# Per-layer semaphore set of the expert mixture, written out as explicit attributes

A Trainium2 kernel in raw Bass, reviewed for correctness before it was run.

## The reference

~~~python
import math
import jax, jax.numpy as jnp
from jax import lax
import numpy as np
D_MODEL = 1024
BATCH = 1
SEQ = 128
DEPTH = 2
DEC_BATCH = 1
DEC_SEQ = 256
PAST_LEN = 128
GRID_W = 64
D_CONV = D_MODEL // 4
D_HYENA = D_MODEL // 4
D_ATTN = D_MODEL - D_CONV - D_HYENA
DIFF_DK = 64
N_HEADS = D_ATTN // (2 * DIFF_DK)
DIFF_DV = 2 * DIFF_DK
IN_COLS = 2 * D_CONV + 3 * D_HYENA + 3 * D_ATTN
CONV_WIDTH = 31
SHORT_WIDTH = 3
HYENA_ORDER = 2
HYENA_EMB = 17
HYENA_BANDS = (HYENA_EMB - 1) // 2
HYENA_HIDDEN = 64
HYENA_MIN_DECAY = math.log(1e-2) / 1.5
HYENA_MAX_DECAY = math.log(1e-2) / 0.3
N_EXPERTS = 64
TOP_K = 8
N_GROUPS = 8
TOPK_GROUPS = 4
GROUP_SCORE_TOP = 2
D_EXPERT = 256
D_SHARED = 256
ROUTED_SCALE = 2.5
EXPERT_BLOCK = 128
Q_BLOCK = 128
ROPE_BASE = 10000.0
EPS = 1e-6
N_MOD = 6
kernel_name = 'diff_hymba_flow_step'
def rms_norm(x, g):
    x32 = x.astype(jnp.float32)
    y = x32 * lax.rsqrt(jnp.mean(x32 * x32, axis=-1, keepdims=True) + EPS)
    return y.astype(x.dtype) * g
def layer_norm(x, g, b):
    x32 = x.astype(jnp.float32)
    mu = jnp.mean(x32, axis=-1, keepdims=True)
    var = jnp.mean(jnp.square(x32 - mu), axis=-1, keepdims=True)
    return ((x32 - mu) * lax.rsqrt(var + EPS)).astype(x.dtype) * g + b
def dwconv(x, w, b):
    pad = (w.shape[0] - 1) // 2
    y = lax.conv_general_dilated(x, w[:, None, :], window_strides=(1,), padding=[(pad, pad)],
                                 dimension_numbers=('NWC', 'WIO', 'NWC'),
                                 feature_group_count=x.shape[-1])
    return y + b
def conformer_group(u, p):
    a = u[..., :D_CONV] * jax.nn.sigmoid(u[..., D_CONV:])
    a = dwconv(a, p['conv_w'], p['conv_b'])
    a = layer_norm(a, p['conv_ln_g'], p['conv_ln_b'])
    return jax.nn.silu(a)
def hyena_filter_spectrum(L, p):
    f32 = jnp.float32
    t = jnp.linspace(0.0, 1.0, L, dtype=f32)
    bands = jnp.linspace(1e-4, HYENA_BANDS - 1, HYENA_BANDS, dtype=f32)
    ang = (2.0 * math.pi / L) * jnp.arange(L, dtype=f32)[:, None] * bands[None, :]
    feats = jnp.concatenate([t[:, None], jnp.cos(ang), -jnp.sin(ang)], axis=-1)
    fr = p['hy_freq'].astype(f32)
    hid = jnp.sin(fr * (feats @ p['hy_w1'].astype(f32) + p['hy_b1'].astype(f32)))
    hid = jnp.sin(fr * (hid @ p['hy_w2'].astype(f32) + p['hy_b2'].astype(f32)))
    filt = (hid @ p['hy_w3'].astype(f32)).reshape(L, 2, HYENA_ORDER, D_HYENA)
    deltas = jnp.abs(jnp.linspace(HYENA_MIN_DECAY, HYENA_MAX_DECAY, D_HYENA, dtype=f32))
    window = jnp.exp(-t[:, None] * deltas[None, :])
    filt = filt * window[:, None, None, :]
    fwd, bwd = filt[:, 0], filt[:, 1]
    k = jnp.concatenate([fwd, jnp.zeros((1, HYENA_ORDER, D_HYENA), f32), bwd[:0:-1]], axis=0)
    return jnp.fft.rfft(k, axis=0)
def hyena_group(u, p):
    L = u.shape[1]
    u = dwconv(u, p['hy_short_w'], p['hy_short_b'])
    v, x1, x2 = jnp.split(u, 3, axis=-1)
    kf = hyena_filter_spectrum(L, p)
    z = v.astype(jnp.float32)
    for o, gate in enumerate((x1, x2)):
        spec = jnp.fft.rfft(z, n=2 * L, axis=1)
        conv = jnp.fft.irfft(spec * kf[None, :, o, :], n=2 * L, axis=1)[:, :L]
        z = gate.astype(jnp.float32) * (conv + p['hy_bias'][o].astype(jnp.float32) * z)
    return z.astype(u.dtype)
def axial_angles(L):
    rows = L // GRID_W
    row = jnp.repeat(jnp.arange(rows), GRID_W).astype(jnp.float32)
    col = jnp.tile(jnp.arange(GRID_W), rows).astype(jnp.float32)
    n = DIFF_DK // 4
    inv = ROPE_BASE ** (-jnp.arange(n, dtype=jnp.float32) / n)
    return row[:, None] * inv[None, :], col[:, None] * inv[None, :]
def rope_half(x, ang):
    x1, x2 = jnp.split(x, 2, axis=-1)
    cos, sin = jnp.cos(ang), jnp.sin(ang)
    return jnp.concatenate([x1 * cos - x2 * sin, x1 * sin + x2 * cos], axis=-1)
def apply_axial_rope(x, ang):
    ang_r, ang_c = ang
    x32 = x.astype(jnp.float32)
    half = DIFF_DK // 2
    out = jnp.concatenate([rope_half(x32[..., :half], ang_r[:, None, :]),
                           rope_half(x32[..., half:], ang_c[:, None, :])], axis=-1)
    return out.astype(x.dtype)
def diff_attention(q, k, v, lam):
    B, H, Lq = q.shape[:3]
    nb = Lq // Q_BLOCK
    scale = DIFF_DK ** -0.5
    k32 = k.astype(jnp.float32)
    v32 = v.astype(jnp.float32)
    qb = jnp.moveaxis(q.astype(jnp.float32).reshape(B, H, nb, Q_BLOCK, 2, DIFF_DK), 2, 0)
    def block(qi):
        s = jnp.einsum('bhqcd,bhkcd->cbhqk', qi, k32) * scale
        pr = jax.nn.softmax(s, axis=-1)
        return jnp.einsum('bhqk,bhkd->bhqd', pr[0] - lam * pr[1], v32)
    o = lax.map(block, qb)
    return jnp.moveaxis(o, 0, 2).reshape(B, H, Lq, DIFF_DV)
def mixer(h, p, l, ctx_kv, ang):
    B, L, _ = h.shape
    u = h @ p['w_in']
    u_a = u[..., :2 * D_CONV]
    u_b = u[..., 2 * D_CONV:2 * D_CONV + 3 * D_HYENA]
    u_c = u[..., 2 * D_CONV + 3 * D_HYENA:]
    y_a = conformer_group(u_a, p)
    y_b = hyena_group(u_b, p)
    q, k, v = jnp.split(u_c, 3, axis=-1)
    q = q.reshape(B, L, N_HEADS, 2, DIFF_DK).transpose(0, 2, 1, 3, 4)
    k = k.reshape(B, L, N_HEADS, 2, DIFF_DK).transpose(0, 2, 1, 3, 4)
    v = v.reshape(B, L, N_HEADS, DIFF_DV).transpose(0, 2, 1, 3)
    if ang is not None:
        q = apply_axial_rope(q, ang)
        k = apply_axial_rope(k, ang)
    if ctx_kv is None:
        k_all, v_all = k, v
    else:
        k_all = jnp.concatenate([ctx_kv[0].astype(k.dtype), k], axis=2)
        v_all = jnp.concatenate([ctx_kv[1].astype(v.dtype), v], axis=2)
    lam_init = 0.8 - 0.6 * math.exp(-0.3 * l)
    f32 = jnp.float32
    lam = (jnp.exp(jnp.sum(p['lam_q1'].astype(f32) * p['lam_k1'].astype(f32)))
           - jnp.exp(jnp.sum(p['lam_q2'].astype(f32) * p['lam_k2'].astype(f32))) + lam_init)
    o = diff_attention(q, k_all, v_all, lam).astype(h.dtype)
    o = rms_norm(o, p['subln_g']) * (1.0 - lam_init)
    o = o.transpose(0, 2, 1, 3).reshape(B, L, D_ATTN)
    y = jnp.concatenate([y_a, y_b, o], axis=-1) @ p['w_out']
    return y, k, v
def swiglu(x, wg, wu, wd):
    return (jax.nn.silu(x @ wg) * (x @ wu)) @ wd
def moe(h, p):
    T, D = h.shape
    f32 = jnp.float32
    s = jax.nn.sigmoid(h.astype(f32) @ p['router_w'].astype(f32))
    sel = s + p['router_b'].astype(f32)
    per_group = N_EXPERTS // N_GROUPS
    gscore = lax.top_k(sel.reshape(T, N_GROUPS, per_group), GROUP_SCORE_TOP)[0].sum(-1)
    _, gidx = lax.top_k(gscore, TOPK_GROUPS)
    gmask = jnp.any(gidx[:, :, None] == jnp.arange(N_GROUPS)[None, None, :], axis=1)
    masked = jnp.where(jnp.repeat(gmask, per_group, axis=1), sel, -jnp.inf)
    _, eidx = lax.top_k(masked, TOP_K)
    w = jnp.take_along_axis(s, eidx, axis=1)
    w = w / jnp.sum(w, axis=-1, keepdims=True) * ROUTED_SCALE
    N = T * TOP_K
    flat_e = eidx.reshape(N)
    flat_tok = jnp.repeat(jnp.arange(T), TOP_K)
    flat_w = w.reshape(N)
    order = jnp.argsort(flat_e)
    se, stok, sw = flat_e[order], flat_tok[order], flat_w[order]
    counts = jnp.bincount(flat_e, length=N_EXPERTS)
    starts = jnp.cumsum(counts) - counts
    pcounts = ((counts + EXPERT_BLOCK - 1) // EXPERT_BLOCK) * EXPERT_BLOCK
    pend = jnp.cumsum(pcounts)
    pstart = pend - pcounts
    dest = pstart[se] + (jnp.arange(N) - starts[se])
    n_blocks = -(-N // EXPERT_BLOCK) + N_EXPERTS
    P = n_blocks * EXPERT_BLOCK
    x_buf = jnp.zeros((P, D), h.dtype).at[dest].set(h[stok])
    w_buf = jnp.zeros((P,), f32).at[dest].set(sw)
    tok_buf = jnp.full((P,), T, jnp.int32).at[dest].set(stok.astype(jnp.int32))
    block_e = jnp.minimum(jnp.searchsorted(pend, jnp.arange(n_blocks) * EXPERT_BLOCK, side='right'),
                          N_EXPERTS - 1)
    wg, wu, wd = p['exp_w_gate'], p['exp_w_up'], p['exp_w_down']
    def expert_block(args):
        xb, e = args
        return swiglu(xb, wg[e], wu[e], wd[e])
    y_buf = lax.map(expert_block, (x_buf.reshape(n_blocks, EXPERT_BLOCK, D), block_e)).reshape(P, D)
    routed = jax.ops.segment_sum(y_buf.astype(f32) * w_buf[:, None], tok_buf, num_segments=T + 1)[:T]
    shared = swiglu(h, p['sh_w_gate'], p['sh_w_up'], p['sh_w_down'])
    return (shared.astype(f32) + routed).astype(h.dtype)
def trunk_layer(x, cond, p, l, ctx_kv, ang):
    mod = cond @ p['w_mod'] + p['b_mod']
    sh1, sc1, g1, sh2, sc2, g2 = jnp.split(mod[:, None, :], N_MOD, axis=-1)
    h = rms_norm(x, p['g_pre_mix']) * (1.0 + sc1) + sh1
    y, k, v = mixer(h, p, l, ctx_kv, ang)
    x = x + g1 * rms_norm(y, p['g_post_mix'])
    h = rms_norm(x, p['g_pre_ffn']) * (1.0 + sc2) + sh2
    B, L, D = x.shape
    y = moe(h.reshape(B * L, D), p).reshape(B, L, D)
    x = x + g2 * rms_norm(y, p['g_post_ffn'])
    return x, k, v
def setup_inputs(seed: int = 0) -> dict:
    key = jax.random.key(seed)
    ks = iter(jax.random.split(key, 48))
    def nrm(shape, scale=1.0):
        return jax.random.normal(next(ks), shape, jnp.float32) * scale
    def gain(shape):
        return 1.0 + nrm(shape, 0.05)
    D = D_MODEL
    return {
        'x_prompt': nrm((BATCH, SEQ, D)),
        'x_sample': nrm((DEC_BATCH, DEC_SEQ, D)),
        'cache_k': nrm((DEC_BATCH, DEPTH, N_HEADS, PAST_LEN, 2 * DIFF_DK)),
        'cache_v': nrm((DEC_BATCH, DEPTH, N_HEADS, PAST_LEN, DIFF_DV)),
        'c': nrm((DEC_BATCH, D)),
        'c_ctx': nrm((D,)),
        'w_mod': nrm((DEPTH, D, N_MOD * D), 0.5 * D ** -0.5),
        'b_mod': nrm((DEPTH, N_MOD * D), 0.02),
        'g_pre_mix': gain((DEPTH, D)),
        'g_post_mix': gain((DEPTH, D)),
        'g_pre_ffn': gain((DEPTH, D)),
        'g_post_ffn': gain((DEPTH, D)),
        'w_in': nrm((DEPTH, D, IN_COLS), D ** -0.5),
        'w_out': nrm((DEPTH, D_CONV + D_HYENA + D_ATTN, D), D ** -0.5),
        'conv_w': nrm((DEPTH, CONV_WIDTH, D_CONV), CONV_WIDTH ** -0.5),
        'conv_b': nrm((DEPTH, D_CONV), 0.02),
        'conv_ln_g': gain((DEPTH, D_CONV)),
        'conv_ln_b': nrm((DEPTH, D_CONV), 0.02),
        'hy_short_w': nrm((DEPTH, SHORT_WIDTH, 3 * D_HYENA), SHORT_WIDTH ** -0.5),
        'hy_short_b': nrm((DEPTH, 3 * D_HYENA), 0.02),
        'hy_w1': nrm((DEPTH, HYENA_EMB, HYENA_HIDDEN), HYENA_EMB ** -0.5),
        'hy_b1': nrm((DEPTH, HYENA_HIDDEN), 0.02),
        'hy_w2': nrm((DEPTH, HYENA_HIDDEN, HYENA_HIDDEN), HYENA_HIDDEN ** -0.5),
        'hy_b2': nrm((DEPTH, HYENA_HIDDEN), 0.02),
        'hy_freq': gain((DEPTH, HYENA_HIDDEN)),
        'hy_w3': nrm((DEPTH, HYENA_HIDDEN, 2 * HYENA_ORDER * D_HYENA), 0.05 * HYENA_HIDDEN ** -0.5),
        'hy_bias': nrm((DEPTH, HYENA_ORDER, D_HYENA), 1.0),
        'lam_q1': nrm((DEPTH, DIFF_DK), 0.1),
        'lam_k1': nrm((DEPTH, DIFF_DK), 0.1),
        'lam_q2': nrm((DEPTH, DIFF_DK), 0.1),
        'lam_k2': nrm((DEPTH, DIFF_DK), 0.1),
        'subln_g': gain((DEPTH, DIFF_DV)),
        'router_w': nrm((DEPTH, D, N_EXPERTS), D ** -0.5),
        'router_b': nrm((DEPTH, N_EXPERTS), 0.01),
        'exp_w_gate': nrm((DEPTH, N_EXPERTS, D, D_EXPERT), D ** -0.5),
        'exp_w_up': nrm((DEPTH, N_EXPERTS, D, D_EXPERT), D ** -0.5),
        'exp_w_down': nrm((DEPTH, N_EXPERTS, D_EXPERT, D), D_EXPERT ** -0.5),
        'sh_w_gate': nrm((DEPTH, D, D_SHARED), D ** -0.5),
        'sh_w_up': nrm((DEPTH, D, D_SHARED), D ** -0.5),
        'sh_w_down': nrm((DEPTH, D_SHARED, D), D_SHARED ** -0.5),
    }
def reference(x_prompt, x_sample, cache_k, cache_v, c, c_ctx, w_mod, b_mod, g_pre_mix, g_post_mix,
              g_pre_ffn, g_post_ffn, w_in, w_out, conv_w, conv_b, conv_ln_g, conv_ln_b, hy_short_w,
              hy_short_b, hy_w1, hy_b1, hy_w2, hy_b2, hy_freq, hy_w3, hy_bias, lam_q1, lam_k1, lam_q2,
              lam_k2, subln_g, router_w, router_b, exp_w_gate, exp_w_up, exp_w_down, sh_w_gate,
              sh_w_up, sh_w_down):
    def params(l):
        return {
            'w_mod': w_mod[l], 'b_mod': b_mod[l],
            'g_pre_mix': g_pre_mix[l], 'g_post_mix': g_post_mix[l],
            'g_pre_ffn': g_pre_ffn[l], 'g_post_ffn': g_post_ffn[l],
            'w_in': w_in[l], 'w_out': w_out[l],
            'conv_w': conv_w[l], 'conv_b': conv_b[l], 'conv_ln_g': conv_ln_g[l], 'conv_ln_b': conv_ln_b[l],
            'hy_short_w': hy_short_w[l], 'hy_short_b': hy_short_b[l],
            'hy_w1': hy_w1[l], 'hy_b1': hy_b1[l], 'hy_w2': hy_w2[l], 'hy_b2': hy_b2[l],
            'hy_freq': hy_freq[l], 'hy_w3': hy_w3[l], 'hy_bias': hy_bias[l],
            'lam_q1': lam_q1[l], 'lam_k1': lam_k1[l], 'lam_q2': lam_q2[l], 'lam_k2': lam_k2[l],
            'subln_g': subln_g[l],
            'router_w': router_w[l], 'router_b': router_b[l],
            'exp_w_gate': exp_w_gate[l], 'exp_w_up': exp_w_up[l], 'exp_w_down': exp_w_down[l],
            'sh_w_gate': sh_w_gate[l], 'sh_w_up': sh_w_up[l], 'sh_w_down': sh_w_down[l],
        }
    cond_ctx = jax.nn.silu(c_ctx)[None, :]
    x = x_prompt
    ctx_k, ctx_v = [], []
    for l in range(DEPTH):
        x, k, v = trunk_layer(x, cond_ctx, params(l), l, None, None)
        b, nh, L = k.shape[:3]
        ctx_k.append(k.reshape(b, nh, L, 2 * DIFF_DK))
        ctx_v.append(v)
    y_prompt = x
    new_cache_k = jnp.stack(ctx_k, axis=1)
    new_cache_v = jnp.stack(ctx_v, axis=1)
    cond_lat = jax.nn.silu(c)
    ang = axial_angles(x_sample.shape[1])
    x = x_sample
    for l in range(DEPTH):
        ck = cache_k[:, l]
        ck = ck.reshape(ck.shape[0], N_HEADS, ck.shape[2], 2, DIFF_DK)
        x, _, _ = trunk_layer(x, cond_lat, params(l), l, (ck, cache_v[:, l]), ang)
    y_sample = x
    return (y_prompt, y_sample, new_cache_k, new_cache_v)
_drawn_inputs = setup_inputs
def setup_inputs(seed=0):
    import zlib
    import numpy as np
    out = dict(_drawn_inputs(seed))
    spreads = {}
    factors = {}
    for name, (base, spread) in spreads.items():
        noise = np.random.default_rng([zlib.crc32(name.encode()), seed]).standard_normal(out[name].shape)
        drawn = base * np.exp(spread * noise) if base else spread * noise
        out[name] = __import__('jax').numpy.asarray(drawn.astype(out[name].dtype))
    for name, factor in factors.items():
        out[name] = (out[name] * factor).astype(out[name].dtype)
    return out
~~~

## The kernel before

This version passed the check below.

Parts that the change does not touch are left out, as marked.

~~~python
import math
from contextlib import ExitStack
import concourse.bass as bass
from concourse import mybir
F32 = mybir.dt.float32
F32R = mybir.dt.float32r
ALU = mybir.AluOpType
ACT = mybir.ActivationFunctionType
AX = mybir.AxisListType.X
P = 128
DM = 1024
KD = DM // P
DEPTH = 2
NT = 3
TOK = NT * P
SEG = ((0, 128, 0), (128, 256, 1))
NH = 4
DK = 64
CW = 31
CPAD = CW // 2
CBW = CPAD + 128 + CPAD + 256 + CPAD
RWW = 1 + 128 + 1 + 256 + 1
CAW = CBW - CW + 1
NE = 64
DE = 256
EPS = 1e-6
NMOD = 12
NCH = NMOD + 3 + 3 + 2
SLOTS = 3
CHW = 4096
EXW = 3 * KD * DE
NPC = 6
BIG = 1.0e30
REPL = -3.0e38
MAGIC = 12582912.0
SEC = ("sh1", "sc1", "g1", "sh2", "sc2", "g2")
UTILES = ("a0", "g0", "a1", "g1", "v0", "v1", "x10", "x11", "x20", "x21")
CONST = {}
_n = 0
for _name, _w in (("ident", 128), ("mean", 128), ("cf2", 512), ("sf2", 512), ("cf1", 128), ("sf1", 128),
                  ("ci2", 512), ("si2", 512), ("ci1", 128), ("si1", 128), ("win", 768), ("win0", 768),
                  ("cos", 64), ("sin", 64), ("tri", 64), ("iota", 384), ("before", 128), ("tokid", 3),
                  ("cond", 16)):
    CONST[_name] = (_n, _n + _w)
    _n += _w
NCONST = _n
PAR = {}
_n = 0
for _name, _w in (("gpre1", 8), ("gpost1", 8), ("gpre2", 8), ("gpost2", 8), ("bmod", 48), ("cw", 62), ("cb", 2),
                  ("lng", 2), ("lnb", 2), ("sw", 18), ("sb", 6), ("hb", 2), ("fr", 1), ("w2", 64),
                  ("w3", 1024), ("hyb", 4), ("lam", 256), ("subln", 1), ("rw", 512), ("rb", 64)):
    PAR[_name] = (_n, _n + _w)
    _n += _w
NPAR = _n
class Own:
    def __init__(self, eng):
        self.eng, self.n = eng, {}
    def sig(self, ins, sem):
        ins.then_inc(sem, 1)
        self.n[id(sem)] = self.n.get(id(sem), 0) + 1
    def wait(self, sem, back=0):
        if self.n.get(id(sem), 0) - back > 0:
            self.eng.wait_ge(sem, self.n[id(sem)] - back)
    def do(self, ins, sem):
        self.sig(ins, sem)
        self.wait(sem)
def build(nc, I, O):
    lam_init = [0.8 - 0.6 * math.exp(-0.3 * l) for l in range(DEPTH)]
    with ExitStack() as ctx:
        def sb(name, shape, dt=F32, c=ctx):
            return c.enter_context(nc.sbuf_tensor(name, shape, dt))
        X = sb("X", [P, NT, DM])
        with ExitStack() as ht:
            HT = sb("HT", [P, KD, TOK], c=ht)
        YH = sb("YH", [P, DM], F32R)
        YL = sb("YL", [P, DM], F32R)
        SCAT = sb("SCAT", [P, TOK], F32R)
        sb("FILL", [P, KD * TOK - 2 * DM - TOK])
        RING = sb("RING", [P, SLOTS * CHW])
        GROW = sb("GROW", [P, 2, DM])
        CST = sb("CST", [P, NCONST])
        PR = sb("PR", [P, NPAR])
        COND = sb("COND", [P, KD, 2])
        MODC = sb("MODC", [P, 6, KD, 2])
        ASC = sb("ASC", [P, 2, KD, 2])
        GC = sb("GC", [P, 2, KD, 2])
        ST = sb("ST", [P, 64])
        HALF = sb("HALF", [P, 4])
        SCR = sb("SCR", [P, 1088])
        RSM = sb("RSM", [P, 200])
        NRD = sb("NRD", [P, 1], mybir.dt.int32)
        with ExitStack() as mx:
            QKV = sb("QKV", [P, NT, 3 * 512], c=mx)
            YT = sb("YT", [P, 8, TOK], c=mx)
            RW = sb("RW", [P, 6, RWW], c=mx)
            CO = sb("CO", [P, 6, TOK], c=mx)
            CB = sb("CB", [P, 2, CBW], c=mx)
            CA = sb("CA", [P, 2, CAW], c=mx)
            SG = sb("SG", [P, 2, TOK], c=mx)
            KS = sb("KS", [P, NT, 2, 2, 256], c=mx)
            QT = sb("QT", [P, NH, TOK], c=mx)
            KT = sb("KT", [P, NH, 512], c=mx)
            VC = sb("VC", [P, NH, P], c=mx)
            YS = sb("YS", [P, NT, 2, 256], c=mx)
            ON = sb("ON", [P, 2, P], c=mx)
        with ExitStack() as me:
            TH = sb("TH", [P, NT, KD, P], F32R, c=me)
            TL = sb("TL", [P, NT, KD, P], F32R, c=me)
            WGH = sb("WGH", [P, KD, 512], F32R, c=me)
            WGL = sb("WGL", [P, KD, 512], F32R, c=me)
            WDH = sb("WDH", [P, 2, 2, 512], F32R, c=me)
            WDL = sb("WDL", [P, 2, 2, 512], F32R, c=me)
            EH = sb("EH", [P, 2, KD, P], F32R, c=me)
            EL = sb("EL", [P, 2, KD, P], F32R, c=me)
            AH = sb("AH", [P, 2, P], F32R, c=me)
            AL = sb("AL", [P, 2, P], F32R, c=me)
            SEL_ = sb("SELT", [P, NT, P], F32R, c=me)
            RHE = sb("RHE", [P, NT, 4], F32R, c=me)
            RH = sb("RH", [P, NT, NE, 2], F32R, c=me)
        RS3 = SCR[:, 0:192].rearrange("p (t e) -> p t e", t=NT)
        SEL = SCR[:, 192:384].rearrange("p (t e) -> p t e", t=NT)
        MAX8 = SCR[:, 384:576].rearrange("p (t g e) -> p t g e", t=NT, g=8)
        WTOK = SCR[:, 576:768].rearrange("p (t e) -> p t e", t=NT)
        SELM = SCR[:, 768:960].rearrange("p (t e) -> p t e", t=NT)
        MSK = SCR[:, 960:1024]
        REP = SCR[:, 1024:1088]
        GSC = RSM[:, 0:24].rearrange("p (t g) -> p t g", t=NT)
        CM1 = RSM[:, 24:88].rearrange("p (i j) -> p i j", i=8)
        CM2 = RSM[:, 88:152].rearrange("p (i j) -> p i j", i=8)
        RNK, PEN, TOP = RSM[:, 152:160], RSM[:, 160:168], RSM[:, 168:176]
        SUM = RSM[:, 176:178]
        LST = RSM[:, 180:188].rearrange("p (b c) -> p b c", b=2)
        POS = RS3
        ACTV = SCR[:, 192:448]
        SGM = SCR[:, 448:704]
        PS = [ctx.enter_context(nc.psum_tensor(f"PS{i}", [P, 512], F32)) for i in range(8)]
        def cst(name, rows=P):
            a, b = CONST[name]
            return CST[0:rows, a:b]
        def par(name, rows=P):
            a, b = PAR[name]
            return PR[0:rows, a:b]
        ident = cst("ident")
        CN = CB[:, :, :].rearrange("p a b -> p (a b)")[:, 0:2 * TOK].rearrange("p (c n) -> p c n", c=2)
        FLT = QKV[:, :, :].rearrange("p a b -> p (a b)")
        FA = FLT[:, 0:1536].rearrange("p (t n) -> p t n", t=NT)
        FB = FLT[:, 1536:3072].rearrange("p (t n) -> p t n", t=NT)
        FW, BW = FLT[:, 3072:3584], FLT[:, 3584:4096]
        HID = CO[0:64, :, :]
        FRS = ST[0:64, 40:43]
        w3a = PAR["w3"][0]
        FEATS, W1 = PR[64:81, w3a:w3a + TOK], PR[64:81, w3a + TOK:w3a + TOK + 64]
        HTF = HT[:, :, :].rearrange("p k t -> p (k t)")
        EX = HTF[:, 0:1536].rearrange("p (b c n) -> p b c n", b=2, c=2)
        PD = HTF[:, 1536:2304].rearrange("p (b n) -> p b n", b=2)
        PT = HTF[:, 2304:3072].rearrange("p (b n) -> p b n", b=2)
        RWF = RW[:, :, :].rearrange("p a b -> p (a b)")
        ZT = RWF[:, 0:768].rearrange("p (t n) -> p t n", t=NT)
        M1 = RWF[:, 768:1280].rearrange("p (a n) -> p a n", a=2)
        M2 = RWF[:, 1280:1792].rearrange("p (a n) -> p a n", a=2)
        RP = YT[:, 4:8, :].rearrange("p a b -> p (a b)")
        XN = YT[:, :, :].rearrange("p a b -> p (a b)").rearrange("p (t d) -> p t d", t=NT)
        XNK = XN.rearrange("p t (q k) -> p t k q", k=KD)
        raw = [RING[:, b * EXW:(b + 1) * EXW] for b in range(2)]
        rawgu = [r[:, 0:4096].rearrange("p (w k f) -> p k w f", w=2, k=KD) for r in raw]
        rawdn = [r[:, 4096:6144].rearrange("p (j h n) -> p h j n", j=2, h=2) for r in raw]
        def piece(q, b):
            if q < 4:
                ks = slice(2 * q, 2 * q + 2)
                return (rawgu[b][:, ks], WGH[:, ks, :].rearrange("p k (w f) -> p k w f", w=2),
                        WGL[:, ks, :].rearrange("p k (w f) -> p k w f", w=2))
            return rawdn[b][:, q - 4], WDH[:, q - 4], WDL[:, q - 4]
        sems = {}
        def sem(name):
            if name not in sems:
                sems[name] = ctx.enter_context(nc.semaphore(name))
            return sems[name]
        const_in, par_in, ctx_in, kv_out, y_out = map(
            sem, ("const_in", "par_in", "ctx_in", "kv_out", "y_out"))
        chunk_in = [sem(f"chunk_in{i}") for i in range(SLOTS)]
        class Mix:
            def __init__(self, l):
                self.raw_in = [sem(f"raw_in{b}_{l}") for b in range(2)]
                for n in ("w_round", "w_split", "pe_piece", "sh_eh", "sh_el", "sh_gu", "sh_at", "sh_dn", "sh_sig",
                          "sh_a1", "sh_act", "sh_ah", "sh_al", "d_sel", "pe_fill", "ev_fill", "pe_list", "pe_at",
                          "a_sig", "d_a1", "d_act", "a_h", "d_al", "d_list", "d_scat", "a_y", "y_ready", "sc_done",
                          "d_shift", "d_rhe", "d_lcp"):
                    setattr(self, n, sem(f"{n}_{l}"))
        mixes = [Mix(l) for l in range(DEPTH)]
        (pe_hid, pe_filt, pe_spec, mod_used, pe_grow, pe_hT, pe_u, pe_ztr, pe_zspec, pe_conv, pe_ln, pe_qk,
         pe_S, pe_PT, pe_O, pe_OT, pe_y, pe_rt, pe_tk, pe_pos) = map(sem, (
             "pe_hid", "pe_filt", "pe_spec", "mod_used", "pe_grow", "pe_hT", "pe_u", "pe_ztr", "pe_zspec",
             "pe_conv", "pe_ln", "pe_qk", "pe_S", "pe_PT", "pe_O", "pe_OT", "pe_y", "pe_rt", "pe_tk",
             "pe_pos"))
        (a_hid, a_spec, a_cond, a_lam, a_grow, a_ss, a_hT, a_u, a_zt, a_ln, a_qk, a_exp, a_PT, a_oss, a_OT,
         a_yss, a_rt, a_tk) = map(sem, (
             "a_hid", "a_spec", "a_cond", "a_lam", "a_grow", "a_ss", "a_hT", "a_u", "a_zt", "a_ln", "a_qk",
             "a_exp", "a_PT", "a_oss", "a_OT", "a_yss", "a_rt", "a_tk"))
        (d_cond, d_fr, d_arg, d_filt, d_mod, d_ms, d_xn, d_hT, d_u, d_cv, d_sc, d_rope, d_ln, d_zs, d_gate,
         d_max, d_P, d_oms, d_on, d_yms, d_x, d_rt, d_tk, d_pos, d_res, d_lam) = map(sem, (
             "d_cond", "d_fr", "d_arg", "d_filt", "d_mod", "d_ms", "d_xn", "d_hT", "d_u", "d_cv", "d_sc",
             "d_rope", "d_ln", "d_zs", "d_gate", "d_max", "d_P", "d_oms", "d_on", "d_yms", "d_x", "d_rt", "d_tk",
             "d_pos", "d_res", "d_lam"))
        p_half, p_pad, p_pow = map(sem, ("p_half", "p_pad", "p_pow"))
        K_FILT, K_MOD, K_AU, K_DU, K_CV, K_SC, K_ROPE, K_LN, K_ZS, K_GATE, K_P, K_RT, K_POS = (
            12, 7, 23, 4, 64, 36, 48, 12, 24, 8, 48, 74, 19)
        def chunk_no(l, i):
            return len(range(i % SLOTS, NCH, SLOTS)) * l + i // SLOTS + 1
        def au(n):
            return {1: 1, 3: 2}[n] if n < 4 else 2 + 2 * (n - 3) if n < 10 else 14 + n - 9
        units = [(t, h) for t in range(NT) for h in range(NH)]
        NUN = len(units)
        POW = {"h0": 1, "att": 2, "y0": 2 + NUN, "h1": 3 + NUN, "y1": 4 + NUN}
        K_POW = 4 + NUN
        def keys(t):
            return (0, 1) if t == 0 else (P, 3)
        block = ctx.enter_context(nc.Block())
        @block.sync
        def _(sp):
            def chunk(l, i):
                j = i - SLOTS
                if j < 0:
                    pass
                elif j < NMOD:
                    sp.wait_ge(mod_used, NMOD * l + j + 1)
                elif j < NMOD + 3:
                    sp.wait_ge(pe_u, 19 * l + min(4 * (j - NMOD + 1), 10))
                else:
                    sp.wait_ge(pe_u, 19 * l + 10 + 3 * (j - NMOD - 2))
                if i < NMOD:
                    src = I["wmod"][l, i]
                elif i < NMOD + 3:
                    src = I["wfm"][l, :, (i - NMOD) * CHW:min((i - NMOD + 1) * CHW, 10 * DM)]
                elif i < NMOD + 6:
                    src = I["wtm"][l, i - NMOD - 3]
                else:
                    src = I["wo"][l, i - NMOD - 6]
                s = i % SLOTS
                sp.dma_start(RING[:, s * CHW:s * CHW + src.shape[-1]], src).then_inc(chunk_in[s], 16)
            def expert(m, b, gate, up, down):
                sp.dma_start(raw[b][:, 0:2048], gate).then_inc(m.raw_in[b], 16)
                sp.dma_start(raw[b][:, 2048:4096], up).then_inc(m.raw_in[b], 16)
                sp.dma_start(raw[b][:, 4096:6144], down).then_inc(m.raw_in[b], 16)
            def row(w, l, e):
                return w[l, bass.ds(e, 1)].rearrange("a (p k) n -> p (a k n)", p=P)
            def routed(m, l, e, b, seen):
                sp.wait_ge(m.w_split, seen)
                expert(m, b, row(I["exp_w_gate"], l, e), row(I["exp_w_up"], l, e), row(I["exp_w_down"], l, e))
            sp.dma_start(CST[:, :], I["consts"]).then_inc(const_in, 16)
            sp.dma_start(PR[:, :], I["par"][0]).then_inc(par_in, 16)
            sp.dma_start(X[:, :, :], I["x"]).then_inc(const_in, 16)
            for l in range(DEPTH):
                for i in range(SLOTS):
                    chunk(l, i)
                if l > 0:
                    sp.wait_ge(d_x, 6 * l)
                sp.dma_start(KT[:, :, P:2 * P], I["ck"][l]).then_inc(ctx_in, 16)
                sp.dma_start(VC[:, :, :], I["cv"][l]).then_inc(ctx_in, 16)
                for i in range(SLOTS, NCH):
                    chunk(l, i)
                for c, out in ((1, "ok"), (2, "ov")):
                    sp.wait_ge(a_u, K_AU * l + au(10 + 3 * c))
                    sp.dma_start(O[out][0, l].rearrange("h s d -> s h d"),
                                 QKV[:, 0, 512 * c:512 * c + 512].rearrange("p (h d) -> p h d", h=NH)).then_inc(kv_out, 16)
                sp.wait_ge(pe_y, 6 * (l + 1))
                m = mixes[l]
                expert(m, 0, I["sh_w_gate"][l].rearrange("(p k) n -> p (k n)", p=P),
                       I["sh_w_up"][l].rearrange("(p k) n -> p (k n)", p=P),
                       I["sh_w_down"][l].rearrange("(p k) n -> p (k n)", p=P))
                sp.wait_ge(m.w_split, 1)
                expert(m, 1, row(I["exp_w_gate"], l, 0), row(I["exp_w_up"], l, 0), row(I["exp_w_down"], l, 0))
                sp.wait_ge(d_pos, K_POS * (l + 1))
                if l + 1 < DEPTH:
                    sp.dma_start(PR[:, :], I["par"][l + 1]).then_inc(par_in, 16)
                routed(m, l, 1, 0, NPC)
                rounds = sp.value_load(NRD[0:1, 0:1], min_val=1, max_val=NT)
                with sp.Fori(0, NE // 2 - 1) as i:
                    routed(m, l, 2 * i + 2, 1, 12 * i + 2 * NPC)
                    routed(m, l, 2 * i + 3, 0, 12 * i + 3 * NPC)
                with sp.If(rounds > 1):
                    with sp.Fori(1, rounds) as r:
                        with sp.Fori(0, NE // 2) as i:
                            routed(m, l, 2 * i, 1, r * (NE * NPC) + 12 * i)
                            routed(m, l, 2 * i + 1, 0, r * (NE * NPC) + (12 * i + NPC))
                sp.wait_ge(m.w_split, rounds * (NE * NPC) + NPC)
            for t in range(NT):
                sp.wait_ge(d_x, 6 * (DEPTH - 1) + 4 + t)
                dst = O["op"][0] if t == 0 else O["os"][0, (t - 1) * P:t * P]
                sp.dma_start(dst, X[:, t, :]).then_inc(y_out, 16)
            sp.wait_ge(y_out, 16 * NT)
            sp.wait_ge(kv_out, 32 * DEPTH)
        @block.gpsimd
        def _(pool):
            own = Own(pool)
            own.do(nc.gpsimd.memset(HALF[:, :], -0.5), p_half)
            def power(src_ready, n, a, w):
                pool.wait_ge(src_ready, n)
                own.sig(nc.gpsimd.tensor_tensor(ST[:, a + w:a + 2 * w], ST[:, a:a + w], HALF[:, 0:w], ALU.pow), p_pow)
            for l in range(DEPTH):
                if l > 0:
                    pool.wait_ge(d_x, 6 * l)
                own.sig(nc.gpsimd.memset(CB[:, :, :], 0.0), p_pad)
                own.sig(nc.gpsimd.memset(RW[:, :, :], 0.0), p_pad)
                power(d_ms, 2 * l + 1, 3, 3)
                for u in range(NUN):
                    power(d_oms, NUN * l + u + 1, 24 + 2 * (u % 2), 1)
                power(d_yms, 4 * l + 2, 12, 3)
                power(d_ms, 2 * l + 2, 3, 3)
                power(d_yms, 4 * l + 4, 12, 3)
        @block.tensor
        def _(pe):
            def mod_chunk(l, i):
                s = i % SLOTS
                pe.wait_ge(chunk_in[s], 16 * (chunk_no(l, i)))
                if i == 0:
                    pe.wait_ge(d_cond, 1)
                w = RING[:, s * CHW:(s + 1) * CHW].rearrange("p (c k q) -> p c k q", c=4, k=KD)
                sec, hf = divmod(i, 2)
                for k in range(KD):
                    for c in range(4):
                        col = (sec * KD + k) * 2
                        mm = nc.tensor.matmul(PS[0][:, col:col + 2], w[:, c, k, :], COND[:, 4 * hf + c, :],
                                              start=(i == 0 and k == 0 and c == 0), stop=(i == NMOD - 1),
                                              skip_group_check=True)
                mm.then_inc(mod_used, 1)
            def spectra(l, q):
                pe.wait_ge(d_filt, K_FILT * l + K_FILT)
                if q == 2:
                    pe.wait_ge(a_spec, 6 * l + 2)
                b = 2 + 2 * (q % 2)
                for part, f in ((0, FA), (1, FB)):
                    if q == 0:
                        w = cst("cf1" if part == 0 else "sf1")
# ... lines 334 to 381 left out
            def mixture_pe(l):
                m = mixes[l]
                for t in range(NT):
                    pe.wait_ge(m.sh_el, t + 1)
                    if t == 0:
                        pe.wait_ge(a_rt, l + 1)
                    for q in range(4):
                        pe.wait_ge(m.w_split, q + 1)
                        mm = gate_up(m, q, t % 2)
                    mm.then_inc(m.sh_gu, 1)
                    if t == 0:
                        pe.wait_ge(d_rt, K_RT * (l + 1))
# ... lines 394 to 400 left out
                        pe.wait_ge(d_pos, K_POS * (l + 1))
                    pe.wait_ge(m.sh_act, t + 1)
                    for j in range(2):
                        mm = nc.tensor.transpose(PS[7][:, j * P:(j + 1) * P], ACTV.rearrange("p (q j) -> p j q", j=2)[:, j, :], ident)
                    mm.then_inc(m.sh_at, 1)
                    pe.wait_ge(m.sh_al, t + 1)
                    if t == 0:
                        pe.wait_ge(a_tk, 6 * (l + 1))
                        pe.wait_ge(d_tk, 6 * (l + 1))
                    for hf in range(2):
                        pe.wait_ge(m.w_split, 5 + hf)
                        mm = down(hf, PS[2 * t + hf][:, :])
                    mm.then_inc(m.sh_dn, 1)
                rounds = pe.value_load(NRD[0:1, 0:1], min_val=1, max_val=NT)
                def fill(E, g, b, free):
                    if g == 0:
                        pe.wait_ge(m.d_sel, E + 1)
                        free()
                    else:
                        pe.wait_ge(m.ev_fill, 4 * E + g)
                    src = TH if g % 2 == 0 else TL
                    for c in range(4):
                        k = 4 * (g // 2) + c
                        for t in range(NT):
                            mm = nc.tensor.matmul(PS[7][:, c * P:(c + 1) * P], src[:, t, k, :], SEL_[:, t, :],
                                                  start=(t == 0), stop=(t == NT - 1))
                    mm.then_inc(m.pe_fill, 1)
                def lists(E):
                    for t in range(NT):
                        mm = nc.tensor.matmul(PS[7][:, 256:260], SEL_[:, t, :], RHE[:, t, :], start=(t == 0), stop=(t == NT - 1))
                    mm.then_inc(m.pe_list, 1)
                def scatter(E, tiles):
                    if 0 in tiles:
                        pe.wait_ge(m.y_ready, 2 * E + 2)
                        pe.wait_ge(m.d_scat, E + 1)
                    for t in tiles:
                        for hf in range(2):
# ... lines 438 to 442 left out
                    if NT - 1 in tiles:
                        mm.then_inc(m.sc_done, 1)
                def step(E, b, prev=True, nxt=True):
                    def free():
                        if prev:
                            pe.wait_ge(m.y_ready, 2 * E)
                        else:
                            pe.wait_ge(m.d_list, E + 1)
                    if prev:
                        pe.wait_ge(m.y_ready, 2 * E - 1)
                    for q in range(4):
                        pe.wait_ge(m.w_split, NPC * E + (NPC + 1 + q))
                        pe.wait_ge(m.ev_fill, 4 * E + (2 if q < 2 else 4))
                        gate_up(m, q, b).then_inc(m.pe_piece, 1)
                        if nxt:
                            fill(E + 1, q, 1 - b, free)
                    if prev:
                        scatter(E - 1, (0, 1))
                    pe.wait_ge(m.d_act, E + 1)
                    if nxt:
                        pe.wait_ge(m.ev_fill, 4 * E + 8)
                    elif prev:
                        pe.wait_ge(m.y_ready, 2 * E)
                    for j in range(2):
                        mm = nc.tensor.transpose(PS[7][:, j * P:(j + 1) * P], ACTV.rearrange("p (q j) -> p j q", j=2)[:, j, :], ident)
                    mm.then_inc(m.pe_at, 1)
                    if nxt:
                        lists(E + 1)
                    if prev:
                        scatter(E - 1, (2,))
                    pe.wait_ge(m.d_al, E + 1)
                    for hf in range(2):
                        pe.wait_ge(m.w_split, NPC * E + (NPC + 5 + hf))
                        if hf == 1 and nxt:
                            pe.wait_ge(m.d_list, E + 2)
                        down(hf, PS[6 + hf][:, :]).then_inc(m.pe_piece, 1)
                def a_round(E0):
                    fill(E0, 0, 0, lambda: None)
                    for g in range(1, 4):
                        fill(E0, g, 0, None)
                    pe.wait_ge(m.ev_fill, 4 * E0 + 4)
                    lists(E0)
                    step(E0, 0, prev=False)
# ... lines 486 to 675 left out
        def _(act):
# ... lines 677 to 703 left out
            def mixture_act(l):
# ... lines 705 to 707 left out
                def rnd(q, b):
                    src, high, _ = piece(q, b)
                    sc.activation(high, src, ACT.Copy).then_inc(m.w_round, 1)
                def tokens(t):
                    if t == 2:
                        act.wait_ge(m.sh_gu, 1)
                    sc.activation(EH[:, t % 2, :, :], HT[:, :, t * P:(t + 1) * P], ACT.Copy).then_inc(m.sh_eh, 1)
                own.wait(a_hT)
                tokens(0)
# ... lines 717 to 726 left out
                for t in range(NT):
                    act.wait_ge(m.sh_gu, t + 1)
                    if t == 0:
                        act.wait_ge(d_pos, K_POS * (l + 1))
                    else:
                        act.wait_ge(m.sh_a1, t)
                    sc.activation(SGM, PS[6][:, 0:DE], ACT.Sigmoid).then_inc(m.sh_sig, 1)
                    if t == 0:
                        tokens(2)
                    act.wait_ge(m.sh_at, t + 1)
                    if t > 0:
                        act.wait_ge(m.sh_dn, t)
                    sc.activation(AH[:, :, :].rearrange("p j s -> p (j s)"), PS[7][:, 0:DE], ACT.Copy).then_inc(m.sh_ah, 1)
                rounds = act.value_load(NRD[0:1, 0:1], min_val=1, max_val=NT)
                def ev(E, g, b):
                    act.wait_ge(m.pe_fill, 4 * E + (g + 1))
                    dst = (EH if g % 2 == 0 else EL)[:, b, 4 * (g // 2):4 * (g // 2) + 4, :]
                    sc.activation(dst.rearrange("p k s -> p (k s)"), PS[7][:, :], ACT.Copy).then_inc(m.ev_fill, 1)
                def step(E, b, raw_n, prev=True, nxt=True):
                    for q in range(4):
                        if q == 3:
                            act.wait_ge(m.pe_piece, NPC * E + 4)
                            sc.activation(SGM, PS[6][:, 0:DE], ACT.Sigmoid).then_inc(m.a_sig, 1)
                        if nxt:
                            ev(E + 1, q, 1 - b)
                            if q == 0:
                                raws(b, raw_n)
                            act.wait_ge(m.pe_piece, NPC * E + (q + 1))
                            rnd(q, b)
                    act.wait_ge(m.pe_at, E + 1)
                    if nxt:
                        act.wait_ge(m.pe_list, E + 2)
                    sc.activation(AH[:, :, :].rearrange("p j s -> p (j s)"), PS[7][:, 0:DE], ACT.Copy).then_inc(m.a_h, 1)
                    for hf in range(2):
                        act.wait_ge(m.pe_piece, NPC * E + (5 + hf))
                        if hf == 0 and prev:
                            act.wait_ge(m.sc_done, E)
                        sc.activation(YH[:, hf * 512:(hf + 1) * 512], PS[6 + hf][:, :], ACT.Copy).then_inc(m.a_y, 1)
                        if nxt:
                            rnd(4 + hf, b)
                def a_round(E0, half):
# ... lines 768 to 778 left out
                    step(E0 + (NE - 1), 1, None, nxt=False)
                    act.wait_ge(m.sc_done, E0 + NE)
                act.wait_ge(m.sh_dn, NT)
                a_round(0, 0)
                with act.If(rounds > 1):
# ... lines 784 to 787 left out
            for l in range(DEPTH):
# ... lines 789 to 863 left out
                own.wait(a_oss)
                def y_ready(t, hf):
                    act.wait_ge(pe_y, 6 * l + 3 * hf + t + 1)
                y_squares(l, 0, y_ready)
                squares(l, 1)
                grow(l, 1)
# ... lines 870 to 878 left out
        def _(dve):
# ... lines 880 to 952 left out
            def mixture_dve(l):
                m = mixes[l]
                def split(n, q, b):
                    dve.wait_ge(m.w_round, n)
                    src, high, low = piece(q, b)
                    v.tensor_tensor(low, src, high.bitcast(F32), ALU.subtract).then_inc(m.w_split, 1)
                def tokens(t):
                    dve.wait_ge(m.sh_eh, t + 1)
                    v.tensor_tensor(EL[:, t % 2, :, :], HT[:, :, t * P:(t + 1) * P], EH[:, t % 2, :, :].bitcast(F32),
                                    ALU.subtract).then_inc(m.sh_el, 1)
                dve.wait_ge(kv_out, 32 * (l + 1))
                tokens(0)
# ... lines 965 to 976 left out
                for t in range(NT):
                    dve.wait_ge(m.sh_sig, t + 1)
                    v.tensor_tensor(ACTV, PS[6][:, 0:DE], SGM, ALU.mult).then_inc(m.sh_a1, 1)
                    dve.wait_ge(m.sh_a1, t + 1)
                    v.tensor_tensor(ACTV, PS[6][:, DE:2 * DE], ACTV, ALU.mult).then_inc(m.sh_act, 1)
                    if t == 0:
                        tokens(2)
                    dve.wait_ge(m.sh_ah, t + 1)
                    v.tensor_tensor(AL[:, :, :].rearrange("p j s -> p (j s)"), PS[7][:, 0:DE],
                                    AH[:, :, :].rearrange("p j s -> p (j s)").bitcast(F32), ALU.subtract).then_inc(m.sh_al, 1)
                rounds = dve.value_load(NRD[0:1, 0:1], min_val=1, max_val=NT)
                def select(E, e, free):
                    if free:
                        dve.wait_ge(m.pe_list, E)
                    pos = POS[:, :, bass.ds(e, 1)].to_broadcast([P, NT, P])
                    slot = cst("iota")[:, 0:P].unsqueeze(1).to_broadcast([P, NT, P])
                    v.tensor_copy(RHE[:, :, 0:2], RH[:, :, bass.ds(e, 1), :].bitcast(F32).rearrange("p t a c -> p (t a) c")).then_inc(m.d_rhe, 1)
                    dve.wait_ge(m.d_rhe, E + 1)
                    v.tensor_tensor(SEL_[:, :, :], slot, pos, ALU.is_equal).then_inc(m.d_sel, 1)
                def lst(E, b):
                    dve.wait_ge(m.pe_list, E + 1)
                    v.tensor_copy(LST[:, b, 1:4], PS[7][:, 256:259]).then_inc(m.d_lcp, 1)
                    dve.wait_ge(m.d_lcp, E + 1)
                    v.tensor_tensor(LST[:, b, 0:1], LST[:, b, 1:2], LST[:, b, 2:3], ALU.add).then_inc(m.d_list, 1)
                def step(E, e, b, prev=True, nxt=True, nxt2=True):
                    for q in range(4):
                        if q == 3:
                            dve.wait_ge(m.a_sig, E + 1)
                            dve.wait_ge(m.d_list, E + 1)
                            v.scalar_tensor_tensor(out=ACTV, in0=PS[6][:, 0:DE], scalar=LST[:, b, 0:1], in1=SGM,
                                                   op0=ALU.mult, op1=ALU.mult).then_inc(m.d_a1, 1)
                            dve.wait_ge(m.d_a1, E + 1)
                            v.tensor_tensor(ACTV, PS[6][:, DE:2 * DE], ACTV, ALU.mult).then_inc(m.d_act, 1)
                        if nxt:
                            split(NPC * E + (2 * NPC + q + 1), q, b)
                    dve.wait_ge(m.a_h, E + 1)
                    v.tensor_tensor(AL[:, :, :].rearrange("p j s -> p (j s)"), PS[7][:, 0:DE],
                                    AH[:, :, :].rearrange("p j s -> p (j s)").bitcast(F32), ALU.subtract).then_inc(m.d_al, 1)
                    if nxt:
                        lst(E + 1, 1 - b)
                    if nxt2:
                        select(E + 2, e + 2, True)
                    if prev:
                        dve.wait_ge(m.sc_done, E)
                    v.tensor_scalar(SCAT[:, :], cst("iota"), LST[:, b, 3:4], None, ALU.is_equal).then_inc(m.d_scat, 1)
                    for hf in range(2):
                        dve.wait_ge(m.a_y, 2 * E + (hf + 1))
                        v.tensor_tensor(YL[:, hf * 512:(hf + 1) * 512], PS[6 + hf][:, :],
                                        YH[:, hf * 512:(hf + 1) * 512].bitcast(F32), ALU.subtract).then_inc(m.y_ready, 1)
                        if nxt:
                            split(NPC * E + (2 * NPC + 5 + hf), 4 + hf, b)
                def a_round(E0):
# ... lines 1029 to 1039 left out
                    step(E0 + (NE - 1), NE - 1, 1, nxt=False, nxt2=False)
                    dve.wait_ge(m.sc_done, E0 + NE)
                a_round(0)
                with dve.If(rounds > 1):
                    with dve.Fori(1, rounds) as r:
                        v.tensor_scalar(POS, POS, -float(P), None, ALU.add).then_inc(m.d_shift, 1)
                        dve.wait_ge(m.d_shift, r)
                        a_round(NE * r)
            dve.wait_ge(const_in, 32)
# ... lines 1049 to 1051 left out
            for l in range(DEPTH):
# ... lines 1053 to 1127 left out
                for c in range(2):
                    for t in (1, 2):
# ... lines 1130 to 1134 left out
                        for g in range(2):
# ... lines 1136 to 1139 left out
                            T = [RP[:, (4 * g + j) * P:(4 * g + j + 1) * P].rearrange("p (g h i) -> p g h i", g=4, h=2) for j in range(4)]
# ... lines 1141 to 1221 left out
_EXPERTS = ("exp_w_gate", "exp_w_up", "exp_w_down", "sh_w_gate", "sh_w_up", "sh_w_down")
_OUTS = (("op", (1, 128, 1024)), ("os", (1, 256, 1024)), ("ok", (1, 2, 4, 128, 128)), ("ov", (1, 2, 4, 128, 128)))
def _constants():
    import numpy as np
    c = {"ident": np.eye(P), "mean": np.full((P, P), 1.0 / 256), "tri": np.tile((np.arange(8)[None] < np.arange(8)[:, None]).reshape(1, 64), (P, 1))}
# ... lines 1227 to 1247 left out
    c["iota"] = np.tile(np.arange(TOK), (P, 1))
# ... lines 1249 to 1256 left out
def kernel(**inputs):
# ... lines 1258 to 1313 left out
    ins = {n: nc.dram_tensor(f"in_{n}", a.shape, F32, kind="ExternalInput").ap() for n, a in arrays.items()}
    outs = {n: nc.dram_tensor(f"out_{n}", s, F32, kind="ExternalOutput").ap() for n, s in _OUTS}
# ... lines 1316 to 1319 left out
~~~

## The change

The mixture phase of each layer owns a set of semaphores, held as attributes of a `Mix` object. This version assigns each attribute by name in `__init__` instead of looping over a tuple of strings with `setattr`. Every semaphore can then be found by searching for its attribute, and the handshakes between the five engines keep their names and order.

~~~diff
--- before.py
+++ after.py
@@ -180,13 +180,39 @@
         chunk_in = [sem(f"chunk_in{i}") for i in range(SLOTS)]
         class Mix:
             def __init__(self, l):
                 self.raw_in = [sem(f"raw_in{b}_{l}") for b in range(2)]
-                for n in ("w_round", "w_split", "pe_piece", "sh_eh", "sh_el", "sh_gu", "sh_at", "sh_dn", "sh_sig",
-                          "sh_a1", "sh_act", "sh_ah", "sh_al", "d_sel", "pe_fill", "ev_fill", "pe_list", "pe_at",
-                          "a_sig", "d_a1", "d_act", "a_h", "d_al", "d_list", "d_scat", "a_y", "y_ready", "sc_done",
-                          "d_shift", "d_rhe", "d_lcp"):
-                    setattr(self, n, sem(f"{n}_{l}"))
+                self.w_round = sem(f"w_round_{l}")
+                self.w_split = sem(f"w_split_{l}")
+                self.pe_piece = sem(f"pe_piece_{l}")
+                self.sh_eh = sem(f"sh_eh_{l}")
+                self.sh_el = sem(f"sh_el_{l}")
+                self.sh_gu = sem(f"sh_gu_{l}")
+                self.sh_at = sem(f"sh_at_{l}")
+                self.sh_dn = sem(f"sh_dn_{l}")
+                self.sh_sig = sem(f"sh_sig_{l}")
+                self.sh_a1 = sem(f"sh_a1_{l}")
+                self.sh_act = sem(f"sh_act_{l}")
+                self.sh_ah = sem(f"sh_ah_{l}")
+                self.sh_al = sem(f"sh_al_{l}")
+                self.d_sel = sem(f"d_sel_{l}")
+                self.pe_fill = sem(f"pe_fill_{l}")
+                self.ev_fill = sem(f"ev_fill_{l}")
+                self.pe_list = sem(f"pe_list_{l}")
+                self.pe_at = sem(f"pe_at_{l}")
+                self.a_sig = sem(f"a_sig_{l}")
+                self.d_a1 = sem(f"d_a1_{l}")
+                self.d_act = sem(f"d_act_{l}")
+                self.a_h = sem(f"a_h_{l}")
+                self.d_al = sem(f"d_al_{l}")
+                self.d_list = sem(f"d_list_{l}")
+                self.d_scat = sem(f"d_scat_{l}")
+                self.a_y = sem(f"a_y_{l}")
+                self.y_ready = sem(f"y_ready_{l}")
+                self.sc_done = sem(f"sc_done_{l}")
+                self.d_shift = sem(f"d_shift_{l}")
+                self.d_rhe = sem(f"d_rhe_{l}")
+                self.d_lcp = sem(f"d_lcp_{l}")
         mixes = [Mix(l) for l in range(DEPTH)]
         (pe_hid, pe_filt, pe_spec, mod_used, pe_grow, pe_hT, pe_u, pe_ztr, pe_zspec, pe_conv, pe_ln, pe_qk,
          pe_S, pe_PT, pe_O, pe_OT, pe_y, pe_rt, pe_tk, pe_pos) = map(sem, (
              "pe_hid", "pe_filt", "pe_spec", "mod_used", "pe_grow", "pe_hT", "pe_u", "pe_ztr", "pe_zspec",
~~~

## The check

The check is the build for the chip, then a run in the instruction-level simulator with its race detector on. The run must end, and the outputs must be finite and agree with the reference within bounds. The ways it can end:

A. it passes
B. a data race: two accesses to the same memory (SBUF, PSUM or DRAM) that nothing orders, a PSUM bank conflict among them
C. a semaphore race: a wait that different increments can meet, or an increment or clear that is not ordered with a wait and can change what the wait sees
D. deadlock or hang: instructions wait on each other for ever, whether the build finds the cycle, the simulator stops, or the run times out
E. NaN or inf turns up in an output or on the way
F. wrong values: finite, but they differ from the reference by more than the check allows
G. a read of memory that was never written or still holds another tile's data, or an access out of bounds
H. the build refuses the kernel: no space, an operand or instruction that the hardware rules do not allow, or a check of the builder such as low-precision accumulation
I. the chip stops the program with an error

## The review, before the run

**What the edit reaches.** Only the body of `Mix.__init__` changes. The helper `sem(name)` returns a cached semaphore by its string and enters a new one when the string is new. Three things could therefore go wrong: an attribute left out, an attribute bound to another attribute's string, or a string that aliases one already in use.

**Attributes left out.** The old tuple has 31 names, and the new body has 31 assignments in the same order, from `w_round` to `d_lcp`. The visible uses were checked against that list:
- PE uses `w_split`, `sh_el`, `sh_gu`, `sh_act`, `sh_at`, `sh_al`, `sh_dn`, `d_sel`, `ev_fill`, `pe_fill`, `pe_list`, `y_ready`, `d_scat`, `sc_done`, `d_list`, `pe_piece`, `d_act`, `pe_at` and `d_al`.
- ScalarE adds `w_round`, `sh_eh`, `sh_a1`, `sh_sig`, `sh_ah`, `a_sig`, `a_h` and `a_y`.
- VectorE adds `d_a1`, `d_rhe`, `d_lcp` and `d_shift`.

These are 31 distinct names, and all are assigned. `raw_in`, which SP uses, keeps its own unchanged line. The left-out code worked with the old attribute set, which is identical, so no `AttributeError` can arise there.

**Swapped or doubled strings.** This is the place that deserves the least trust, because one slip would merge two counters. Each line was compared left against right. The near-twins are all correct:
- `sh_at`/`pe_at`
- `sh_al`/`d_al`
- `sh_ah`/`a_h`
- `sh_a1`/`d_a1`
- `sh_act`/`d_act`
- `sh_eh`/`sh_el`
- `pe_fill`/`ev_fill`
- `pe_list`/`d_list`
- `sh_sig`/`a_sig`

No string appears twice, and each carries `_{l}`, so layer 0 and layer 1 stay separate. That matters because the waits count from zero in each layer, as in `pe.wait_ge(m.sh_gu...)`-style handshakes with no `l` term.

**Aliasing with the global set.** Global names such as `a_hT`, `d_tk` and `pe_rt` never end in `_0` or `_1`, and `chunk_in{i}` has no layer suffix. There is no collision.

**Number of semaphores.** The total is 3 `chunk_in`, 5 DMA semaphores, 2 × 33 for the mixes, 20 for PE, 18 for ScalarE, 26 for VectorE and 3 for Pool, which is 141. The Trainium skill's overview page gives 256 per NeuronCore; some of those are reserved. The total is the same as before, and so is the creation order, so any numbering is unchanged too.

**Scope.** `sem` and `l` resolve as before: `sem` is a local of `build` captured by the method, and `l` is the constructor argument. No class attribute named `sem` shadows it.

**Counts, as a sanity check on the unchanged protocol.** For one round, `w_split` reaches 12 before the steps (shared expert plus expert 0). Steps 0 to 62 have `nxt` true and add 63 × 6 = 378, making 390. SP's last wait is `rounds * (NE * NPC) + NPC` = 384 + 6 = 390. PE's last wait is `NPC * E + (NPC + 5 + hf)` with E = 63 and hf = 1, also 390. `y_ready` gains 2 per step and `sc_done` 1, matching `2 * E + 2` and `E0 + NE`. No increment or wait value is edited.

**Buffers, PSUM banks and numerics.** No instruction, operand, access pattern, bank, view or dtype changes. The reuse of `PS[7]` by fills, lists and transposes is still ordered by `ev_fill`, `pe_list`, `d_list` and `y_ready`, each bound to the semaphore it had before. The emitted instruction streams should be identical to those of the version that passed, so data races, uninitialised reads, hangs and wrong values have no new source.

Chances: A 97%, B 0.5%, C 0.5%, D 0.5%, E 0.2%, F 0.5%, G 0.2%, H 0.5%, I 0.1%.

Forecast: A.

## The result

The version passed the check.

## Why

The printed code decides this by comparison. The version before passed the same check, and the diff touches only `Mix.__init__`. What must hold is that each attribute is still bound to the semaphore of the same string, and that creation order is unchanged.

**Completeness.** The old tuple held 31 names. The new body assigns 31 attributes, from `self.w_round` to `self.d_lcp`, in the same order and after the unchanged `self.raw_in` line. The left-out code ran against the old set, so it can ask for no attribute that is now missing. A dropped line, say `self.d_lcp`, would fail with an attribute error as soon as `lst` in `mixture_dve` is traced.

**Distinct strings.** `sem(name)` returns the cached object when the name is known:

`if name not in sems:`

A doubled string would therefore merge two counters without any complaint from this helper. Suppose `self.d_al` had been given `sh_al`'s string.
- The shared expert raises `sh_al` three times, once per token tile.
- `pe.wait_ge(m.d_al, E + 1)` would then find at least E + 3 after E finished steps, and would pass at once.
- The `down(0, ...)` that follows could read `AL` while VectorE writes it. `AH` would be exposed too, because no other printed wait ahead of `down(0, ...)` puts PE behind `a_h`.

No such line exists: all 31 strings differ, and each matches its attribute's name.

**Layer suffix.** Waits such as `act.wait_ge(m.sh_gu, t + 1)` carry no `l` term and count from zero in each layer. Every new line keeps `_{l}`. Without it, layer 1 would start with the three increments of layer 0 on `sh_gu`. At tiles 1 and 2 ScalarE could then read `PS[6]` before PE had written that tile's gate and up products; at tile 0 its wait on `d_pos` also stands in the way.

**Aliases with other semaphores.** The cache is shared with the global names and with `chunk_in{i}`. None of the printed ones ends in an underscore and a layer number, so no mixture string meets one of them.

**Numbers.** No increment or wait value is edited. With one round, the visible formulas still close: `w_split` goes from 12 by 63 × 6 to 390, which is SP's last `rounds * (NE * NPC) + NPC` and PE's last `NPC * E + (NPC + 5 + hf)` at E = 63. The semaphores created in the printed code come to 141, against the 256 on the core, of which some are reserved.

**What the evidence does not settle.** The instruction streams of the two versions were not compared, so their identity is inferred from the source. The slips above are worked out on paper and not run. The pass also does not show that every wait of the protocol is needed. It shows only that the protocol holds under the check's inputs, as the earlier pass did.

## On a chip

Nothing shown covers a run on a chip for either version. By the code, the edit changes no instruction, so whatever the earlier version would do on hardware should carry over. PSUM collisions and DMA timing, which the skill pages describe from hardware measurements, stay as open as they were.

## The review in hindsight

The deciding step was right: treat the edit as a mapping from attribute to string, count 31 against 31, and compare the near-twins one by one. The argument that left-out code "worked with the old attribute set, which is identical" also closes the part that cannot be read.

There is one real flaw. The review illustrates the layer suffix with "`pe.wait_ge(m.sh_gu...)`-style handshakes", but no printed line is of that form. PE increments that semaphore with `mm.then_inc(m.sh_gu, 1)`, and it is ScalarE that waits, in `act.wait_ge(m.sh_gu, t + 1)`. The conclusion about suffixes stands, but the quotation should have been copied from the code.

The total of 141 counts only semaphores created in the printed lines. The review states it as the whole total, which the left-out lines neither confirm nor deny.

## What to carry to other kernels

When a generated set of names is written out by hand, check it as a mapping: the same count, each left side against its own string, no string twice, and every suffix kept. With a caching factory a doubled string raises no error in the factory; it merges two counters and can let waits pass early. Check the creation order as well. If both match, what is left to question is the protocol that was there before, and an earlier pass does not prove that protocol safe on a chip.
